# A change to a kernel

A Trainium2 kernel in raw Bass. Each change is traced through the code before it is run; then its result is given, and at the end why.

## The inputs

From the reference program:

~~~python
D_MODEL = 2048
BATCH = 1
SEQ = 256
DEPTH = 1
N_HEADS = 16
HEAD_DIM = 128
ATTN_WIDTH = N_HEADS * HEAD_DIM
MOBA_BLOCK = 256
MOBA_TOPK = 3
Q_CHUNK = 64
CONV_WIDTH = 1024
CONV_KERNEL = 31
D_FF = 5632
LN_EPS = 1e-5
DN_ALPHA = (2 * DEPTH) ** 0.25
DN_BETA = (8 * DEPTH) ** -0.25
IN_SPLITS = [ATTN_WIDTH, ATTN_WIDTH, ATTN_WIDTH, 2 * CONV_WIDTH, D_MODEL, D_MODEL]
IN_COLS = sum(IN_SPLITS)
kernel_name = "moba_conformer_gated_hybrid_deepnorm"
_drawn_inputs = setup_inputs
def setup_inputs(seed: int = 0) -> dict:
    key = jax.random.key(seed)
    ks = jax.random.split(key, 24)
    f32 = jnp.float32
    nrm = lambda k, shape, s: jax.random.normal(k, shape, f32) * s
    gain = lambda k, n: 1.0 + nrm(k, (DEPTH, n), 0.02)
    bias = lambda k, n: nrm(k, (DEPTH, n), 0.02)
    return {
        "x": jax.random.normal(ks[0], (BATCH, SEQ, D_MODEL), f32),
        "ln1_g": gain(ks[1], D_MODEL), "ln1_b": bias(ks[2], D_MODEL),
        "ffn1_wg": nrm(ks[3], (DEPTH, D_MODEL, D_FF), D_MODEL ** -0.5),
        "ffn1_wu": nrm(ks[4], (DEPTH, D_MODEL, D_FF), D_MODEL ** -0.5),
        "ffn1_wd": nrm(ks[5], (DEPTH, D_FF, D_MODEL), DN_BETA * D_FF ** -0.5),
        "w_in": nrm(ks[6], (DEPTH, D_MODEL, IN_COLS), D_MODEL ** -0.5),
        "conv_dw": nrm(ks[7], (DEPTH, CONV_KERNEL, 1, CONV_WIDTH), CONV_KERNEL ** -0.5),
        "conv_db": bias(ks[8], CONV_WIDTH),
        "conv_ln_g": gain(ks[9], CONV_WIDTH), "conv_ln_b": bias(ks[10], CONV_WIDTH),
        "w_conv_out": nrm(ks[11], (DEPTH, CONV_WIDTH, D_MODEL), DN_BETA * CONV_WIDTH ** -0.5),
        "w_attn_out": nrm(ks[12], (DEPTH, ATTN_WIDTH, D_MODEL), DN_BETA * ATTN_WIDTH ** -0.5),
        "w_out": nrm(ks[13], (DEPTH, D_MODEL, D_MODEL), DN_BETA * D_MODEL ** -0.5),
        "ln2_g": gain(ks[14], D_MODEL), "ln2_b": bias(ks[15], D_MODEL),
        "ffn2_wg": nrm(ks[16], (DEPTH, D_MODEL, D_FF), D_MODEL ** -0.5),
        "ffn2_wu": nrm(ks[17], (DEPTH, D_MODEL, D_FF), D_MODEL ** -0.5),
        "ffn2_wd": nrm(ks[18], (DEPTH, D_FF, D_MODEL), DN_BETA * D_FF ** -0.5),
        "ln3_g": gain(ks[19], D_MODEL), "ln3_b": bias(ks[20], D_MODEL),
    }
def setup_inputs(seed=0):
    import zlib
    import numpy as np
    out = dict(_drawn_inputs(seed))
    spreads = {}
    factors = {'ln1_g': 2.681,
     'ln1_b': 2.69,
     'conv_db': 8.0,
     'conv_ln_g': 160.699,
     'conv_ln_b': 168.867,
     'ln2_g': 2.757,
     'ln2_b': 2.718,
     'ln3_g': 24.644,
     'ln3_b': 24.365}
    for name, (base, spread) in spreads.items():
        noise = np.random.default_rng([zlib.crc32(name.encode()), seed]).standard_normal(out[name].shape)
        drawn = base * np.exp(spread * noise) if base else spread * noise
        out[name] = __import__('jax').numpy.asarray(drawn.astype(out[name].dtype))
    for name, factor in factors.items():
        out[name] = (out[name] * factor).astype(out[name].dtype)
    return out
~~~

## The kernel

This version passes the check below. Parts that the changes do not touch are left out, as marked.

~~~python
from contextlib import ExitStack
import numpy as np
import concourse.bass as bass
from concourse import mybir
F32 = mybir.dt.float32
F32R = mybir.dt.float32r
ACT = mybir.ActivationFunctionType
ALU = mybir.AluOpType
AX_X = mybir.AxisListType.X
P = 128
D = 2048
T = 256
TT = T // P
FF = 5632
H = 16
DH = 128
# ... lines 17 to 22 left out
COLS = 512
UK = 2
# ... lines 25 to 31 stand in the diff
KF = FF // P
UF = KF // UK
KC = CC // P
UC = KC // UK
NFF = FF // COLS
ND = D // COLS
BLK = COLS // P
HG = 4
NG = H // HG
NORM_ORDER = ((0, 0), (0, 1), (1, 0), (1, 1), (0, 2), (0, 3), (1, 2), (1, 3))
SC = 3 * P
STEP = 32
QD = P // STEP
GK = 4
# ... lines 46 to 50 left out
A11, A21, A12, A22, S1, S2, S3, S4 = range(8)
BX, BY, BZ, BW = range(4)
# ... lines 53 to 78 stand in the diff
        self.at, self.first, self.load_at, self.row_no, self.sum_no, self.tail = {}, {}, {}, {}, {}, []
        self.order, self.freed, self.begin, self.rows_end = [], [], [], []
        n = rows = sums = 0
        for f in range(2):
# ... lines 83 to 85 left out
                self.load_at[f, 0, g] = len(self.order)
                self.load(f, "gu"[g // PIECES], 0, g % PIECES, n + g)
# ... lines 88 to 97 stand in the diff
                    else:
                        j, c = rows_of(b)[name]
                        self.load(f, "d", c, j, self.at[f, b, last])
# ... lines 101 to 114 left out
    def load(self, f, matrix, chunk, piece, last):
        self.order.append((f, matrix, chunk, piece))
        self.freed.append(last)
    def slots(self):
        where, wait, count, seen = [], [], [], [0] * SLOTS
# ... lines 120 to 126 stand in the diff
                count.append(seen[x])
                free[x] = self.freed[k]
# ... lines 129 to 150 left out
        earlier = sum(self.raw(k) == s for k in range(j))
# ... lines 152 to 163 left out
    conv_in = Segment(None, 4 * UD, 4, 1)
# ... lines 165 to 171 left out
def build(nc, stream, groups, xT, x, ln, conv_ln, conv_w, conv_b, consts, out):
    conv_in, first_q, heads, gates, attn_out, conv_out, mix_out = segments()
    G = Groups()
# ... lines 175 to 178 left out
    with ctx:
# ... lines 180 to 194 left out
        res = place("res", [P, TT, D])
# ... lines 196 to 200 left out
        at = [x_at]
# ... lines 202 to 205 left out
        xF_hi = ffn("xF_hi", [P, 8, 2 * GK, P], F32R)
# ... lines 207 to 210 left out
        hT_hi = ffn("hT_hi", [P, 2 * BLK, T], F32R)
        hT_lo = ffn("hT_lo", [P, 2 * BLK, T], F32R)
# ... lines 213 to 216 left out
        c_sb = ffn("c_sb", [P, TT, COLS])
# ... lines 218 to 220 left out
        act_sb = place("act_sb", [P, TT, COLS])
        h_in = place("h_in", [P, TT, QD, BLK, STEP], at=act_at)
        ident = place("ident", [P, P])
        stats = place("stats", [P, TT, ND, 6])
        mv = place("mv", [P, TT, 2])
# ... lines 226 to 234 left out
        ln_gb = {0: place("ln1_gb", [P, 2, D], at=more_at)}
        ln_gb[2] = ln_gb[0]
        at = [hid_at]
# ... lines 238 to 255 left out
        ln_gb[1] = place("ln2_gb", [P, 2, D], at=x_at + 4 * S1 * 2 * GK * P)
# ... lines 257 to 260 left out
        acc = ctx.enter_context(nc.psum_tensor("acc", [P, 4, COLS], F32))
        tb = ctx.enter_context(nc.psum_tensor("tb", [P, 4, COLS], F32))
        def sem(name):
            return ctx.enter_context(nc.semaphore(name))
# ... lines 265 to 280 left out
        g_used = sem("g_used")
# ... lines 282 to 286 left out
        emptied = sem("emptied")
# ... lines 288 to 292 left out
        gated_ffn = sem("gated_ffn")
        upped = sem("upped")
        multiplied = sem("multiplied")
# ... lines 296 to 303 stand in the diff
        ident_loaded = sem("ident_loaded")
        gb_loaded = sem("gb_loaded")
# ... lines 306 to 310 left out
        var_ready = sem("var_ready")
        rstd_ready = sem("rstd_ready")
# ... lines 313 to 334 left out
        b_ln1 = 0
# ... lines 336 to 350 left out
        def wait_lo(engine, n):
            if n < HALVES:
                engine.wait_ge(half_lo, 2 * (n + 1))
            else:
# ... lines 355 to 366 stand in the diff
            n = ((A11, A12), (A21, A22))[t][p // 2]
            blocks = slice(GK * (p % 2), GK * (p % 2 + 1))
            return xF_hi[:, n, blocks], xF_lo[:, n, blocks]
        def source(f, b, name):
            return g_raw[slot_of[G.load_at[f, b, name]]]
        def row_banks(b, name):
# ... lines 373 to 380 stand in the diff
        bank_sets = (acc, tb)
        def f32(ap):
            return ap.bitcast(F32)
# ... lines 384 to 475 left out
        def _(act):
# ... lines 477 to 520 left out
            def g_split(n, source):
                if n >= RING:
                    act.wait_ge(g_used, n - RING + 1)
                if N1 <= n < N1 + RING:
                    act.wait_ge(unit_used, max(u for u in range(mix_out.unit(ND - 1, UD)) if (u + SPLIT0) % SPLIT // 2 == n % RING) + 1)
                act.activation(g_hi[:, n % RING], source[:], ACT.Copy).then_inc(g_hi_ready, 1)
            def loaded(k):
                act.wait_ge(g_loaded[slot_of[k]], 16 * loads_before(k))
            def silu(f, b):
                act.wait_ge(g_used, after_up(f, b))
                if ups(f, b):
                    act.wait_ge(h_lo, TT * ups(f, b))
                for t in range(TT):
# ... lines 534 to 540 stand in the diff
                    act.wait_ge(s_made, 4 * f + n + 1)
                    act.activation(xF_hi[:, s_n], raw_F[:, s_n], ACT.Copy).then_inc(x_hi, 1)
# ... lines 543 to 551 left out
            def split_loaded(f, b, name, load):
                loaded(G.load_at[f, b, load])
                split(f, b, name, load)
            def split_sum(f, b, name, load, total):
                act.wait_ge(t_ready, G.sum_no[f, b, total])
                split(f, b, name, load)
            def seed(f, b, name):
                j, c = rows_of(b)[name]
                if name == "D1" or (name == "D4" and b == 1):
                    if b > 1:
                        act.wait_ge(upped, TT * ((NFF - 1) * f + b - 1))
                    else:
                        act.wait_ge(multiplied, TT * ups(f, 0) + TT)
# ... lines 565 to 571 stand in the diff
                    act.wait_ge(ln_ready, 18)
                for t, bank in enumerate(row_banks(b, name)):
                    act.activation(bank, res[:, t, c * COLS:(c + 1) * COLS], ACT.Copy,
                                   scale=1.0 if j else ALPHA).then_inc(seeded, 1)
            def empty(f, b, name):
                j, c = rows_of(b)[name]
                act.wait_ge(g_used, G.at[f, b, name] + 1)
                for t, bank in enumerate(row_banks(b, name)):
                    act.activation(res[:, t, c * COLS:(c + 1) * COLS], bank, ACT.Copy).then_inc(emptied, 1)
            def fork(f, b, dst, src, behind):
# ... lines 582 to 588 stand in the diff
                X, Y, Z, W = (tb[:, bank] for bank in (BX, BY, BZ, BW))
                split_loaded(f, b, "P1", "qa")
                split_sum(f, b, "P5", "qa", "T1")
# ... lines 592 to 611 left out
            def full_block(f, b):
                X, Y, Z, W = (bank_sets[b % 2][:, bank] for bank in (BX, BY, BZ, BW))
# ... lines 614 to 643 left out
                split_loaded(f, b, "P2a", "ga")
                split_loaded(f, b, "P2b", "gb")
                seed(f, b, "D4")
# ... lines 647 to 693 stand in the diff
            for q, blocks in enumerate((slice(0, 2), slice(2, 4), slice(4, 8))):
                act.wait_ge(x_loaded[q], 16)
                act.activation(xF_hi[:, A11:A21 + 1, blocks], x_stage[:, blocks].rearrange("p k (t n) -> p t k n", t=TT),
                               ACT.Copy).then_inc(x_hi, 1)
                for h in ((0,), (1,), (2, 3))[q]:
                    two = slice(2 * (h % 2), 2 * (h % 2) + 2)
                    act.wait_ge(half_loaded[h], 16)
                    act.activation(g_hi[:, h // 2, two], g_raw[slot_of[h // 2]][:, two], ACT.Copy).then_inc(half_hi, 1)
            for p in (2, 3):
                act.wait_ge(x_loaded[p + 1], 16)
                for t in range(TT):
                    act.activation(piece(p, t)[0], x_stage[:, GK * p:GK * (p + 1), t * P:(t + 1) * P],
                                   ACT.Copy).then_inc(x_hi, 1)
# ... lines 707 to 718 left out
            def conv_ahead(n):
                hi(conv_in, 0, *((0, 1, 2, 3), (4,), (5,), (6,), (7,))[n])
# ... lines 721 to 826 left out
        def _(dve):
            steps = [0]
            pieces_done = [0]
            def lo(seg, i, *units):
                for j in units:
                    dve.wait_ge(hi_ready, seg.unit(i, j) + 1)
                    s = seg.split(j)
                    dve.tensor_tensor(w_lo[:, s], raw[:, seg.raw(j)], f32(w_hi[:, s]),
                                      ALU.subtract).then_inc(lo_ready, 1)
# ... lines 836 to 840 left out
            def block_lo(dst, hi_part, bank, done):
                dve.wait_ge(lhs_hi, done)
                dve.tensor_tensor(dst, tb[:, bank].rearrange("p (b n) -> p b n", b=BLK), f32(hi_part),
                                  ALU.subtract).then_inc(lhs_lo, 1)
# ... lines 845 to 856 left out
            def lo_group(f, b, name, load):
                g_lo_of(G.at[f, b, name], source(f, b, load))
# ... lines 859 to 878 left out
            def up_rows(f, b, t):
                bank, n = ((BZ, 2), (BW, 3))[t]
                behind = ("P3b", "P5b")[t] if is_full(b) else ("P3", "u3")[t]
                dve.wait_ge(forked, forks(f, b, n))
                dve.wait_ge(g_used, G.at[f, b, behind] + 1)
                dve.tensor_tensor(c_sb[:, t], bank_sets[b % 2][:, bank], c_sb[:, t], ALU.subtract).then_inc(upped, 1)
            def hidden_lo(f, b):
                for t in range(TT):
                    dve.wait_ge(h_hi, TT * ups(f, b) + t + 1)
                    dve.tensor_tensor(by_step(hT_lo, b, t), h_in[:, t], f32(by_step(hT_hi, b, t)),
                                      ALU.subtract).then_inc(h_lo, 1)
            def half_sums_before(f, b):
                qa, ra, ua = (source(f, b, name) for name in ("qa", "ra", "ua"))
                load_done(f, b, "ra")
                split_done(f, b, "P1")
                add(qa, qa, ra)
                load_done(f, b, "ua")
                dve.wait_ge(t_ready, G.sum_no[f, b, "T1"])
                add(ra, ra, ua)
            def second_half_sum(f, b):
                qa = source(f, b, "qa")
                split_done(f, b, "P5")
                add(qa, qa, source(f, b, "ua"))
            def fourth_half_sum(f, b):
                qa = source(f, b, "qa")
                split_done(f, b, "P6")
                load_done(f, b, "ga")
                add(qa, qa, source(f, b, "ga"))
# ... lines 907 to 928 left out
            def full_block(f, b):
                qa, qb, ra, ua, ub, gb = (source(f, b, name) for name in ("qa", "qb", "ra", "ua", "ub", "gb"))
# ... lines 931 to 960 left out
                lo_group(f, b, "P2a", "ga")
                up_rows(f, b, 0)
                lo_group(f, b, "P2b", "gb")
# ... lines 964 to 1014 stand in the diff
                    x11, x21 = (x_stage[:, 0:2 * GK, t * P:(t + 1) * P] for t in range(TT))
                    x12, x22 = (x_stage[:, 2 * GK:4 * GK, t * P:(t + 1) * P] for t in range(TT))
# ... lines 1017 to 1027 left out
            def factor_lo(f, n):
                s_n = (S1, S3, S2, S4)[n]
                dve.wait_ge(x_hi, 7 + 4 * f + n + 1)
                dve.tensor_tensor(xF_lo[:, s_n], raw_F[:, s_n], f32(xF_hi[:, s_n]), ALU.subtract).then_inc(x_lo, 1)
# ... lines 1032 to 1038 left out
                        else:
                            factor_lo(f, m)
# ... lines 1041 to 1049 stand in the diff
                dve.scalar_tensor_tensor(out=res[:, t, cols], in0=res[:, t, cols], scalar=ALPHA, in1=acc[:, t],
                                         op0=ALU.mult, op1=ALU.add).then_inc(acc_out[0], 1)
            def row_stats(t, c, cols, use):
                dve.wait_ge(acc_out[0], 2 * use + t + 1)
                return dve.bn_stats(stats[:, t, c], res[:, t, cols])
            def finish_stats(t, last, groups):
                dve.wait_ge(ln_step, step(last))
# ... lines 1057 to 1063 stand in the diff
                pieces_done[0] += len(pieces)
# ... lines 1065 to 1071 stand in the diff
                    dve.wait_ge(ln_step, mark)
                    dve.scalar_tensor_tensor(out=res[:, t, cols], in0=act_sb[:, p % 2], scalar=rstd[:, t],
                                             in1=gb[:, 1, cols], op0=ALU.mult, op1=ALU.add).then_inc(ln_ready, 1)
            last_cols = slice((ND - 1) * COLS, D)
            def norm(n, b0, ahead, last_rows, dst):
                gb = ln_gb[n]
                def piece_lo(m):
                    t, p = NORM_ORDER[m]
                    hi_part, lo_part = dst(p, t)
# ... lines 1081 to 1091 stand in the diff
                dve.wait_ge(rstd_ready, rs[0] + 2)
                norm_pieces(1, (0, 1), gb)
                piece_lo(2)
# ... lines 1095 to 1103 left out
                ahead(4)
                norm_pieces(1, (3,), gb)
# ... lines 1106 to 1122 stand in the diff
                return row_stats(t, ND - 1, last_cols, use)
            rs = [0]
            def rows_before(seg, i, u0, ahead, between):
                cols = bass.ds(COLS * (i - 1), COLS)
# ... lines 1127 to 1134 left out
            for q, blocks in enumerate((slice(0, 2), slice(2, 4), slice(4, 8))):
                dve.wait_ge(x_hi, q + 1)
                dve.tensor_tensor(xF_lo[:, A11:A21 + 1, blocks], x_stage[:, blocks].rearrange("p k (t n) -> p t k n", t=TT),
                                  f32(xF_hi[:, A11:A21 + 1, blocks]), ALU.subtract).then_inc(x_lo, 1)
                for h in ((0,), (1,), (2, 3))[q]:
                    two = slice(2 * (h % 2), 2 * (h % 2) + 2)
                    dve.wait_ge(half_hi, h + 1)
                    dve.tensor_tensor(g_lo[:, h // 2, two], g_raw[slot_of[h // 2]][:, two],
                                      f32(g_hi[:, h // 2, two]), ALU.subtract).then_inc(half_lo, 1)
            for p in (2, 3):
                for t in range(TT):
                    dve.wait_ge(x_hi, 3 + 2 * (p - 2) + t + 1)
                    dve.tensor_tensor(piece(p, t)[1], x_stage[:, GK * p:GK * (p + 1), t * P:(t + 1) * P],
# ... lines 1148 to 1159 stand in the diff
                    tile_full(conv_in, 0, c, last, t)
                    dve.tensor_tensor(act_sb[:, t], act_sb[:, t], acc[:, 2 + t], ALU.mult).then_inc(acc_out[1], 1)
# ... lines 1162 to 1289 left out
            with dve.Fori(1, ND) as i:
                rows_before(mix_out, i, u0_mix, lambda: lo(mix_out, i, 0, 1, 2, 3), lambda: None)
# ... lines 1292 to 1323 stand in the diff
            def add_from_hbm(f, b, onto, name, ready):
                k = G.load_at[f, b, name]
# ... lines 1326 to 1332 stand in the diff
                    hidden_out(f, b)
                    hidden_in(f, b)
# ... lines 1335 to 1341 left out
            for n in range(4 * TT):
                if n == 3 * TT:
                    round_trips(1)
                pool.wait_ge(var_ready, n + 1)
# ... lines 1346 to 1348 left out
        def _(pe):
            def product(out_ap, x, k, rows, s, b, begin, end):
                cols = slice(b * COLS, (b + 1) * COLS)
# ... lines 1352 to 1379 left out
            def rows_out(seg, u0, x, behind_last, tail):
                g = groups_of(seg.n)
                with pe.Fori(1, ND) as i:
                    chunk(seg, i - 1, 0, seg.n, 0, x, i + (u0 - 1), groups=g[-tail:])
                    chunk(seg, i, 0, seg.n, 0, x, i + u0, groups=g[:-tail])
                chunk(seg, ND - 1, 0, seg.n, 0, x, u0 + ND - 1, groups=[range(g[-tail][0], seg.n)], after=behind_last)
# ... lines 1386 to 1400 left out
            def product_group(f, b, name, bank, factor, half=0, begin=False):
                n = G.at[f, b, name]
                wait_lo(pe, n)
                for blk in range(GK):
                    mm = mm3(bank, xF_hi[:, factor, GK * half + blk], xF_lo[:, factor, GK * half + blk], n, blk,
                             begin and blk == 0, blk == GK - 1)
                mm.then_inc(g_used, 1)
            def plain_group(f, b, name, banks, p, second=None):
                n = G.at[f, b, name]
                wait_lo(pe, n)
                for t in range(TT):
                    if t and second:
                        second()
                    for blk in range(GK):
                        mm = mm3(banks[t], piece(p, t)[0][:, blk], piece(p, t)[1][:, blk], n, blk, False, blk == GK - 1)
                mm.then_inc(g_used, 1)
            def plain_half(f, use, ready, after):
                n = G.first[f, 0] + PIECES * use
                banks = (acc[:, BZ], acc[:, BW]) if use else (acc[:, 0], acc[:, 1])
                for pair in ((0, 1), (2, 3)):
                    for t in range(TT):
                        if f and use == 0 and pair[0] == 0:
                            pe.wait_ge(acc_out[0], TT * (u0_mix + ND - 1) + t + 1)
                        for p in pair:
                            if t == 0 and not (f == 0 and use == 0 and p < HALVES):
                                wait_lo(pe, n + p)
                            for half in range(2):
# ... lines 1428 to 1431 left out
                                for blk in (2 * half, 2 * half + 1):
                                    mm = mm3(banks[t], piece(p, t)[0][:, blk], piece(p, t)[1][:, blk], n + p, blk,
                                             p == 0 and blk == 0, p == PIECES - 1 and blk == GK - 1)
                                if t == 1 and half == 1:
                                    mm.then_inc(g_used, 1)
                                if (2 * p + half, t) in after:
                                    after[(2 * p + half, t)]()
            def wait_fork(f, b, n):
                pe.wait_ge(forked, forks(f, b, n))
            def wait_empty(f, b, name):
                pe.wait_ge(emptied, TT * (G.row_no[f, b, name] + 1))
            def down_tile(n, bank, j, t, begin, end, after={}):
                for blk in range(GK):
                    cols = slice(t * P, (t + 1) * P)
# ... lines 1446 to 1453 stand in the diff
                n, (j, c) = G.at[f, b, name], rows_of(b)[name]
                wait_lo(pe, n)
                pe.wait_ge(h_lo, TT * ups(f, j) + TT)
                for t, bank in enumerate(row_banks(b, name)):
                    pe.wait_ge(seeded, TT * G.row_no[f, b, name] + t + 1)
                    mm = down_tile(n, bank, j, t, False, True)
                mm.then_inc(g_used, 1)
            def first_block(f):
                b = 1
                X, Y, Z, W = (tb[:, bank] for bank in (BX, BY, BZ, BW))
# ... lines 1464 to 1479 left out
            def full_block(f, b):
                X, Y, Z, W = (bank_sets[b % 2][:, bank] for bank in (BX, BY, BZ, BW))
# ... lines 1482 to 1500 left out
                product_group(f, b, "P4a", X, A22, 0)
                product_group(f, b, "P2a", Y, A12, 0)
# ... lines 1503 to 1555 stand in the diff
            def ffn(f, ready, after, behind):
                plain_half(f, 0, ready, after)
                if f:
                    pe.wait_ge(acc_out[1], 2 * u1_end)
                plain_half(f, 1, {}, {})
                pe.wait_ge(x_lo, 11 + 4 * f)
# ... lines 1562 to 1570 stand in the diff
                pe.wait_ge(ln_ready, r0 + n + 1)
                if b0 or n >= 4:
# ... lines 1573 to 1585 left out
            def first_turn():
                pe.wait_ge(ident_loaded, 16)
# ... lines 1588 to 1591 left out
            def turn_conv(n):
                for t in range(TT):
                    pe.wait_ge(acc_out[1], 2 * n + t + 1)
                    if n == 1:
# ... lines 1596 to 1601 stand in the diff
            chunk(conv_in, 0, 3 * UD, UD, 1, xT, 1)
            chunk(first_q, 0, 0, UD, 0, xT, u0_q, after={(3, 0): lambda: turn_conv(1)})
            pe.wait_ge(ch_ready, 4)
            with pe.Fori(0, NG) as g:
# ... lines 1606 to 1624 left out
                def outputs():
                    pe.wait_ge(pT_ready, HG * g + HG)
                    for h in range(HG):
                        o = tb[:, h // 2, (h % 2) * T:(h % 2 + 1) * T]
                        cols = slice(h * DH, (h + 1) * DH)
                        pe.matmul(o, vt[:, 0, cols], pT[:, h, 0:T], start=True, stop=False)
                        mm = pe.matmul(o[:, P:T], vt[:, 1, cols], pT[:, h, T:SC], start=False, stop=True)
# ... lines 1632 to 1725 left out
~~~

## The check

Each version is built for the chip and then run in the instruction-level simulator with its race detector on. The run must end, and the outputs must be finite and agree with the reference within bounds. A version can fail by a data race, a semaphore race, a deadlock, NaN or inf, wrong values, a read of memory that it has not written, or a refusal by the build. The simulator fills memory that was never written with NaN and refuses most reads of bytes that still belong to an earlier tile.

## Change 1, to the kernel above

~~~diff
--- before.py
+++ after.py
@@ -25,7 +25,7 @@
 UNIT = UK * COLS
 RAW = 4
 SPLIT = 8
-SPLIT0 = 4
+SPLIT0 = 2
 GROUP = 4
 KD = D // P
 UD = KD // UK
@@ -53,26 +53,25 @@
 FULL = ("P1a", "P1b", "D1", "D2", "P5a", "P5b", "P6a", "P3a", "P6b", "P3b", "P7a", "P7b", "D3", "P4a", "P2a", "P2b",
         "D4", "P4b")
 FIRST = ("P1", "P5", "P2", "u1", "P6", "u3", "P7", "P3", "g1", "D3", "P4", "g3", "D4")
-LAST = ("P1", "D1", "P5", "P2", "u1", "P6", "u3", "P7", "P3", "g1", "P4", "g3")
 HALF_SOURCE = {"P1": "qa", "P5": "qa", "P6": "qa", "P4": "qa", "P7": "ra", "P3": "ua", "P2": "ga", "u1": "rb", "u3": "ub",
                "g1": "qb", "g3": "gb"}
 FULL_LOADS = {"qa": "P4a", "qb": "P4b", "ra": "P7a", "D1": "D1", "ua": "P3a", "D2": "D2", "rb": "P7b", "ub": "P3b",
               "D3": "D3", "gb": "P2b", "ga": "P2a", "D4": "D4"}
 FIRST_LOADS = {"qa": "P4", "ra": "P7", "ua": "P3", "ga": "u3", "rb": "u1", "ub": "u3", "qb": "g1", "D3": "D3", "gb": "g3",
                "D4": "D4"}
-LAST_LOADS = {"qa": "P4", "ra": "P7", "D1": "D1", "ua": "P3", "ga": "u3", "rb": "u1", "ub": "u3", "qb": "g1", "gb": "g3"}
 WEIGHTS = {"qa": ("g", 0), "qb": ("g", 1), "ga": ("g", 2), "gb": ("g", 3), "ra": ("u", 0), "rb": ("u", 1), "ua": ("u", 2),
            "ub": ("u", 3)}
 FULL_SUMS = ("T1a", "T3a", "T2a", "T2b", "T4b")
 HALF_SUMS = ("T1", "T3", "T2", "T4")
-TAIL = ((8, 3), (9, 0), (9, 1), (9, 2), (10, 0), (10, 1), (10, 2), (9, 3), (10, 3))
+TAIL = ((9, 0), (9, 1), (10, 0), (10, 1), (10, 2), (10, 3))
+TAIL_SEEDS = ((0, 0), (0, 1), (1, 0), (1, 1), (2, 0), (3, 0), (2, 1), (3, 1))
 def is_full(b):
-    return 2 <= b < NFF - 1
+    return 2 <= b < NFF
 def rows_of(b):
     if b == 1:
         return {"D3": (0, 0), "D4": (0, 1)}
     if b == NFF - 1:
-        return {"D1": (b - 2, 2)}
+        return {"D1": (b - 2, 2), "D2": (b - 2, 3), "D3": (b - 1, 2), "D4": (b - 1, 3)}
     return {"D1": (b - 2, 2), "D2": (b - 2, 3), "D3": (b - 1, 0), "D4": (b - 1, 1)}
 class Groups:
     def __init__(self):
@@ -88,10 +87,10 @@
             n += PLAIN
             for b in range(1, NFF):
                 self.first[f, b] = n
-                groups = FIRST if b == 1 else LAST if b == NFF - 1 else FULL
+                groups = FIRST if b == 1 else FULL
                 for g, name in enumerate(groups):
                     self.at[f, b, name] = n + g
-                for name, last in (FIRST_LOADS if b == 1 else LAST_LOADS if b == NFF - 1 else FULL_LOADS).items():
+                for name, last in (FIRST_LOADS if b == 1 else FULL_LOADS).items():
                     self.load_at[f, b, name] = len(self.order)
                     if name in WEIGHTS:
                         self.load(f, WEIGHTS[name][0], b, WEIGHTS[name][1], self.at[f, b, last])
@@ -120,7 +119,7 @@
         for f in range(2):
             free = {x: n - SLOTS for n, x in enumerate((4, 5, 0, 1, 2, 3) if f else (0, 1, 4, 5, 2, 3))}
             for k in range(self.begin[f][1], self.begin[f + 1][1]):
-                x = min(free, key=lambda y: free[y])
+                x = min((4, 5) if not f and k >= self.begin[1][1] - 2 else free, key=lambda y: free[y])
                 where.append(x)
                 wait.append(free[x] if free[x] >= 0 else None)
                 seen[x] += 1
@@ -296,8 +295,10 @@
         squared = sem("squared")
         h_hi = sem("h_hi")
         h_lo = sem("h_lo")
-        rows_done = sem("rows_done")
-        row0_full = sem("row0_full")
+        rows_full = sem("rows_full")
+        tail_seeded = sem("tail_seeded")
+        tail_out = sem("tail_out")
+        h_turned = sem("h_turned")
         hid_out = [sem(f"hid_out{t}") for t in range(TT)]
         hid_in = [sem(f"hid_in{t}") for t in range(TT)]
         res_loaded = sem("res_loaded")
@@ -355,12 +356,12 @@
                 engine.wait_ge(g_lo_ready, lo_count(n))
         def ups(f, b):
             return NFF * f + b
-        def rows_count(f, c):
-            return TT * (ND * f + c + 1)
         def forks(f, b, n):
             return 4 * ((NFF - 1) * f + b - 1) + n + 1
         def fulls(f, b):
-            return 16 * ((NFF - 3) * f + b - 1)
+            return 16 * ((NFF - 2) * f + b - 1)
+        def trips(f, b):
+            return (NFF - 1) * f + b
         def after_up(f, b):
             return G.tail[f] if b == NFF - 1 else G.first[f, b + 1]
         def piece(p, t):
@@ -373,8 +374,13 @@
             z = name in ("D1", "D4")
             banks = bank_sets[(b - 1) % 2]
             return [banks[:, bank] for bank in ((BZ, BW) if z else (BX, BY))]
-        def tail_banks(c):
-            return [(tb, tb, acc, acc)[c][:, 2 * (0, 1, 0, 1)[c] + t] for t in range(TT)]
+        def tail_bank(c, t):
+            return (tb if c < 2 else acc)[:, 2 * t + c % 2]
+        def last_turn(t):
+            return acc[:, (BY, BX)[t]].rearrange("p (b n) -> p b n", b=BLK)
+        def last_hidden(tensor, t):
+            n = BLK * ((NFF - 1) % 2)
+            return tensor[:, n:n + BLK, t * P:(t + 1) * P]
         def by_step(tensor, b, t):
             n = BLK * (b % 2)
             return tensor[:, n:n + BLK, t * P:(t + 1) * P].rearrange("p b (a n) -> p a b n", a=QD)
@@ -534,7 +540,7 @@
                     act.activation(act_sb[:, t], bank_sets[b % 2][:, t if b == 0 else (BY, BX)[t]], ACT.Silu).then_inc(gated_ffn, 1)
             def hidden_hi(f, b):
                 for t in range(TT):
-                    act.wait_ge(hid_in[t], 16 * QD * (ups(f, b) + 1))
+                    act.wait_ge(hid_in[t], 16 * QD * (trips(f, b) + 1))
                     act.activation(by_step(hT_hi, b, t), h_in[:, t], ACT.Copy).then_inc(h_hi, 1)
             def factors_hi(f):
                 for n, s_n in enumerate((S1, S3, S2, S4)):
@@ -565,7 +571,7 @@
                 elif name == "D2" or b == 1:
                     act.wait_ge(gated_ffn, TT * ups(f, b - 1) + TT)
                 else:
-                    act.wait_ge(emptied, TT * (G.row_no[f, b, {"D3": "D2", "D4": "D1"}[name]] + 1))
+                    act.wait_ge(emptied, TT * (G.row_no[f, b, "D1" if name == "D4" and b < NFF - 1 else "D2"] + 1))
                 if j == 0 and f == 0:
                     act.wait_ge(res_loaded, 16)
                 if j == 0 and f == 1:
@@ -582,7 +588,7 @@
                 act.wait_ge(g_used, G.at[f, b, behind] + 1)
                 act.activation(dst, src, ACT.Copy).then_inc(forked, 1)
             def save(f, b, t, behind):
-                act.wait_ge(hid_out[t], 16 * ups(f, b))
+                act.wait_ge(hid_out[t], 16 * trips(f, b))
                 fork(f, b, c_sb[:, t], bank_sets[b % 2][:, BX], behind)
             def first_block(f):
                 b = 1
@@ -647,47 +653,48 @@
                 split_loaded(f, b, "D4", "D4")
                 empty(f, b, "D3")
                 split_sum(f, b, "P4b", "qb", "T4b")
-            def last_block(f):
+            def silu_last(f, t):
                 b = NFF - 1
-                X, Y, Z, W = (acc[:, bank] for bank in (BX, BY, BZ, BW))
-                split_loaded(f, b, "P1", "qa")
-                seed(f, b, "D1")
-                split_loaded(f, b, "D1", "D1")
-                empty(f, b - 1, "D4")
-                split_sum(f, b, "P5", "qa", "T1")
-                silu(f, b - 1)
-                split_loaded(f, b, "P2", "ga")
-                fork(f, b, Y, X, "P1")
-                split_loaded(f, b, "u1", "rb")
-                empty(f, b, "D1")
-                split_sum(f, b, "P6", "qa", "T2")
-                act.wait_ge(emptied, TT * (G.row_no[f, b - 1, "D4"] + 1))
-                fork(f, b, Z, W, "P5")
-                split_loaded(f, b, "u3", "ub")
-                split_sum(f, b, "P7", "ra", "T3")
-                split_loaded(f, b, "P3", "ua")
-                save(f, b, 0, "P6")
-                split_loaded(f, b, "g1", "qb")
-                hidden_hi(f, b - 1)
-                split_sum(f, b, "P4", "qa", "T4")
-                save(f, b, 1, "P7")
-                split_loaded(f, b, "g3", "gb")
+                act.wait_ge(g_used, G.at[f, b, ("P2b", "P4b")[t]] + 1)
+                act.wait_ge(h_lo, TT * ups(f, b))
+                act.activation(act_sb[:, t], bank_sets[b % 2][:, (BY, BX)[t]], ACT.Silu).then_inc(gated_ffn, 1)
+            def hidden_hi_last(f):
+                for t in range(TT):
+                    act.wait_ge(h_turned, TT * f + t + 1)
+                    act.activation(last_hidden(hT_hi, t), last_turn(t), ACT.Copy).then_inc(h_hi, 1)
+            def seed_last(f, first, last):
+                for c, t in TAIL_SEEDS[first:last]:
+                    act.activation(tail_bank(c, t), res[:, t, c * COLS:(c + 1) * COLS], ACT.Copy).then_inc(tail_seeded, 1)
             def tail(f):
                 b = NFF - 1
-                for g in range(len(TAIL)):
+                def split_tail(g):
                     k = G.load_at[f, "tail", g]
                     loaded(k)
                     g_split(G.tail[f] + g, g_raw[slot_of[k]])
-                    if g == 2:
-                        silu(f, b)
-                    if g == 4:
-                        hidden_hi(f, b)
+                silu_last(f, 0)
+                split_tail(0)
+                split_tail(1)
+                empty(f, b, "D4")
+                act.wait_ge(emptied, TT * G.rows_end[f])
+                seed_last(f, 0, 4)
+                split_tail(2)
+                silu_last(f, 1)
+                split_tail(3)
+                hidden_hi_last(f)
+                split_tail(4)
+                act.wait_ge(h_lo, TT * ups(f, b) + TT)
+                act.wait_ge(upped, TT * ((NFF - 1) * f + b))
+                seed_last(f, 4, 8)
+                split_tail(5)
+                if f == 0:
+                    for c in (2, 3):
+                        act.wait_ge(rows_full, ND * f + c + 1)
+                        act.activation(res[:, 0, c * COLS:(c + 1) * COLS], tail_bank(c, 0), ACT.Copy).then_inc(tail_out, 1)
             def ffn(f):
                 plain_block_rest(f)
                 first_block(f)
-                for b in range(2, NFF - 1):
+                for b in range(2, NFF):
                     full_block(f, b)
-                last_block(f)
                 tail(f)
             def loads_before(k):
                 return slot_count[k] - sum(slot_of[h] == slot_of[k] for h in range(HALVES))
@@ -964,51 +971,35 @@
                 lo_group(f, b, "D4", "D4")
                 up_rows(f, b, 1)
                 lo_group(f, b, "P4b", "qb")
-            def last_block(f):
+            def gate_last(f, t):
                 b = NFF - 1
-                lo_group(f, b, "P1", "qa")
-                lo_group(f, b, "D1", "D1")
-                half_sums_before(f, b)
-                lo_group(f, b, "P5", "qa")
-                second_half_sum(f, b)
-                gate_rows(f, b - 1)
-                lo_group(f, b, "P2", "ga")
-                lo_group(f, b, "u1", "rb")
-                lo_group(f, b, "P6", "qa")
-                fourth_half_sum(f, b)
-                lo_group(f, b, "u3", "ub")
-                lo_group(f, b, "P7", "ra")
-                lo_group(f, b, "P3", "ua")
-                lo_group(f, b, "g1", "qb")
-                hidden_lo(f, b - 1)
-                lo_group(f, b, "P4", "qa")
-                up_rows(f, b, 0)
-                lo_group(f, b, "g3", "gb")
-                up_rows(f, b, 1)
-            def rows_out(f, c):
-                cols = slice(c * COLS, (c + 1) * COLS)
-                dve.wait_ge(g_used, G.tail[f] + TAIL.index((NFF - 1, c)) + 1)
-                for t in range(TT):
-                    add_to_rows(f, c, t)
-                for t in range(TT):
-                    dve.wait_ge(rows_done, rows_count(f, c) - TT + t + 1)
-                    dve.bn_stats(stats[:, t, c], res[:, t, cols])
-            def add_to_rows(f, c, t):
-                cols = slice(c * COLS, (c + 1) * COLS)
-                dve.wait_ge(emptied, TT * G.rows_end[f])
-                dve.tensor_tensor(res[:, t, cols], res[:, t, cols], tail_banks(c)[t], ALU.add).then_inc(rows_done, 1)
+                dve.wait_ge(gated_ffn, TT * ups(f, b) + t + 1)
+                dve.wait_ge(upped, TT * ((NFF - 1) * f + b - 1) + t + 1)
+                dve.scalar_tensor_tensor(out=act_sb[:, t], in0=act_sb[:, t], scalar=0.5, in1=c_sb[:, t],
+                                         op0=ALU.mult, op1=ALU.mult).then_inc(multiplied, 1)
+            def hidden_lo_last(f):
+                for t in range(TT):
+                    dve.wait_ge(h_hi, TT * ups(f, NFF - 1) + t + 1)
+                    dve.tensor_tensor(last_hidden(hT_lo, t), last_turn(t), f32(last_hidden(hT_hi, t)),
+                                      ALU.subtract).then_inc(h_lo, 1)
             def tail(f):
-                b = NFF - 1
-                for g in range(len(TAIL)):
+                def lo_tail(g):
                     g_lo_of(G.tail[f] + g, g_raw[slot_of[G.load_at[f, "tail", g]]])
-                    if g == 2:
-                        gate_rows(f, b)
-                    if g == 4:
-                        hidden_lo(f, b)
-                for c in range(ND - 1):
-                    if f == 0 and c == ND - 2:
-                        lo(conv_in, 0, 0, 1)
-                    rows_out(f, c)
+                gate_last(f, 0)
+                lo_tail(0)
+                lo_tail(1)
+                lo_tail(2)
+                gate_last(f, 1)
+                lo_tail(3)
+                hidden_lo_last(f)
+                lo_tail(4)
+                lo_tail(5)
+            def stats_last(f, t, c):
+                if t == 0:
+                    dve.wait_ge(rows_full, ND * f + c + 1)
+                else:
+                    dve.wait_ge(g_used, G.tail[f] + 2 + c + 1)
+                return dve.bn_stats(stats[:, t, c], tail_bank(c, t))
             def factor_sum(f, n):
                 m = 4 * f
                 if f == 0:
@@ -1041,9 +1032,8 @@
             def ffn(f):
                 plain_block_rest(f)
                 first_block(f)
-                for b in range(2, NFF - 1):
+                for b in range(2, NFF):
                     full_block(f, b)
-                last_block(f)
                 tail(f)
             def add_rows(t, cols, seg, i, uses):
                 tile_full(seg, i, 0, seg.n - 1, t)
@@ -1057,7 +1047,7 @@
                 done = step(dve.bn_aggr(mv[:, t], stats[:, t, 0:groups].rearrange("p a b -> p (a b)")))
                 dve.wait_ge(ln_step, done)
                 dve.tensor_scalar(var_eps[:, t], mv[:, t, 1:2], EPS, None, ALU.add).then_inc(var_ready, 1)
-            def norm_pieces(t, pieces, gb):
+            def norm_pieces(t, pieces, gb, source=None):
                 marks = []
                 if pieces_done[0]:
                     dve.wait_ge(ln_ready, pieces_done[0])
@@ -1065,7 +1055,8 @@
                 for p in pieces:
                     cols = slice(p * COLS, (p + 1) * COLS)
                     marks.append(step(dve.scalar_tensor_tensor(
-                        out=act_sb[:, p % 2], in0=res[:, t, cols], scalar=mv[:, t, 0:1], in1=gb[:, 0, cols],
+                        out=act_sb[:, p % 2], in0=source(p, t) if source else res[:, t, cols], scalar=mv[:, t, 0:1],
+                        in1=gb[:, 0, cols],
                         op0=ALU.subtract, op1=ALU.mult)))
                 for p, mark in zip(pieces, marks):
                     cols = slice(p * COLS, (p + 1) * COLS)
@@ -1081,11 +1072,9 @@
                     block_lo(lo_part, hi_part, 2 * t + p % 2, b0 + m + 1)
                 ahead(0)
                 finish_stats(0, last_rows(0), ND)
-                ahead(5)
                 dve.wait_ge(gb_loaded, 32 * (n + 1))
                 dve.wait_ge(rstd_ready, rs[0] + 1)
                 norm_pieces(0, (0, 1), gb)
-                ahead(6)
                 piece_lo(0)
                 finish_stats(1, last_rows(1), ND)
                 piece_lo(1)
@@ -1106,17 +1095,6 @@
                 piece_lo(6)
                 piece_lo(7)
                 rs[0] += 2
-            def ffn_last_rows(f):
-                def last_rows(t):
-                    c = ND - 1
-                    if t == 0:
-                        dve.wait_ge(row0_full, f + 1)
-                    else:
-                        dve.wait_ge(g_used, G.tail[f] + len(TAIL))
-                    add_to_rows(f, c, t)
-                    dve.wait_ge(rows_done, rows_count(f, c) - TT + t + 1)
-                    return dve.bn_stats(stats[:, t, c], res[:, t, last_cols])
-                return last_rows
             def mix_last_rows(t):
                 use = u0_mix + ND - 1
                 add_rows(t, last_cols, mix_out, ND - 1, use)
@@ -1148,12 +1126,48 @@
                                       f32(piece(p, t)[0]), ALU.subtract).then_inc(x_lo, 1)
                 g_lo_of(p, g_raw[slot_of[p]])
             ffn(0)
-            def conv_ahead(n):
-                lo(conv_in, 0, *((), (4,), (5,), (6,), (7,), (2,), (3,))[n])
+            def norm_first(gb):
+                def piece_lo(m):
+                    t, p = NORM_ORDER[m]
+                    hi_part, lo_part = to_xT(p, t)
+                    block_lo(lo_part, hi_part, 2 * t + p % 2, b_ln1 + m + 1)
+                last = [stats_last(0, 0, c) for c in range(ND)][-1]
+                finish_stats(0, last, ND)
+                dve.wait_ge(gb_loaded, 32)
+                dve.wait_ge(rstd_ready, rs[0] + 1)
+                norm_pieces(0, (0, 1), gb, tail_bank)
+                lo(conv_in, 0, 0, 1)
+                stats_last(0, 1, 0)
+                stats_last(0, 1, 1)
+                stats_last(0, 1, 2)
+                piece_lo(0)
+                lo(conv_in, 0, 2)
+                piece_lo(1)
+                finish_stats(1, stats_last(0, 1, 3), ND)
+                lo(conv_in, 0, 3)
+                dve.wait_ge(rstd_ready, rs[0] + 2)
+                norm_pieces(1, (0,), gb, tail_bank)
+                norm_pieces(1, (1,), gb, tail_bank)
+                piece_lo(2)
+                dve.wait_ge(tail_out, 2)
+                norm_pieces(0, (2,), gb)
+                piece_lo(3)
+                lo(conv_in, 0, 4)
+                norm_pieces(0, (3,), gb)
+                piece_lo(4)
+                lo(conv_in, 0, 5)
+                norm_pieces(1, (2,), gb, tail_bank)
+                piece_lo(5)
+                lo(conv_in, 0, 6)
+                norm_pieces(1, (3,), gb, tail_bank)
+                lo(conv_in, 0, 7)
+                piece_lo(6)
+                piece_lo(7)
+                rs[0] += 2
             def to_xT(p, t):
                 blocks, cols = slice(BLK * p, BLK * (p + 1)), slice(t * P, (t + 1) * P)
                 return xT_hi[:, blocks, cols], xT_lo[:, blocks, cols]
-            norm(0, b_ln1, conv_ahead, ffn_last_rows(0), to_xT)
+            norm_first(ln_gb[0])
             def conv_value(c, last, use):
                 for t in range(TT):
                     dve.wait_ge(acc_out[0], 2 * use + t + 1)
@@ -1292,32 +1306,35 @@
                 lo(mix_out, i, 4, 5, 6, 7)
             n2, k2 = G.first[1, 0], G.load_at[1, 0, 0]
             def up_ahead(n):
-                for g in ((0, 1), (2,), (), (3,), (), (), ())[n]:
+                for g in ((0, 1), (2,), (), (3,), ())[n]:
                     g_lo_of(n2 + g, g_raw[slot_of[k2 + g]])
             norm(1, b_ln2, up_ahead, mix_last_rows, piece)
             ffn(1)
-            last_rows = ffn_last_rows(1)
-            finish_stats(0, last_rows(0), ND)
+            gb = ln_gb[2]
+            finish_stats(0, [stats_last(1, 0, c) for c in range(ND)][-1], ND)
             dve.wait_ge(gb_loaded, 96)
             dve.wait_ge(rstd_ready, rs[0] + 1)
-            norm_pieces(0, (0, 1), ln_gb[2])
-            finish_stats(1, last_rows(1), ND)
-            norm_pieces(0, (2, 3), ln_gb[2])
+            norm_pieces(0, (0, 1), gb, tail_bank)
+            stats_last(1, 1, 0)
+            norm_pieces(0, (2, 3), gb, tail_bank)
+            stats_last(1, 1, 1)
+            stats_last(1, 1, 2)
+            finish_stats(1, stats_last(1, 1, 3), ND)
             dve.wait_ge(rstd_ready, rs[0] + 2)
-            norm_pieces(1, (0, 1), ln_gb[2])
-            norm_pieces(1, (2, 3), ln_gb[2])
+            norm_pieces(1, (0, 1), gb, tail_bank)
+            norm_pieces(1, (2, 3), gb, tail_bank)
         @block.gpsimd
         def _(pool):
             nc.gpsimd.memset(minus_half[:], -0.5).then_inc(half_ready, 1)
             pool.wait_ge(half_ready, 1)
             def hidden_out(f, b):
                 for t in range(TT):
-                    pool.wait_ge(squared, TT * ups(f, b) + t + 1)
+                    pool.wait_ge(squared, TT * trips(f, b) + t + 1)
                     pool.dma_start(bounce[t].rearrange("a p c b n -> (a p) (c b n)"),
                                  h_sq[:, t].rearrange("p c b n -> p (c b n)")).then_inc(hid_out[t], 16)
             def hidden_in(f, b):
                 for t in range(TT):
-                    pool.wait_ge(hid_out[t], 16 * (ups(f, b) + 1))
+                    pool.wait_ge(hid_out[t], 16 * (trips(f, b) + 1))
                     for c in range(QD):
                         pool.dma_start(h_in[STEP * c:STEP * (c + 1), t].rearrange("p a b n -> p a (b n)"),
                                      bounce[t, :, :, c].rearrange("a p b n -> p a (b n)")).then_inc(hid_in[t], 16)
@@ -1326,7 +1343,7 @@
                 pool.dma_start(out=source(f, b, onto)[:].rearrange("p k n -> p (k n)"), in_=groups[k],
                                accum_op=ALU.add).then_inc(ready, 16)
             def round_trips(f):
-                for b in range(NFF):
+                for b in range(NFF - 1):
                     if is_full(b + 1):
                         pool.wait_ge(g_lo_ready, lo_count(G.at[f, b + 1, "P1b"]))
                         add_from_hbm(f, b + 1, "qb", "rb", t1b_ready)
@@ -1446,8 +1463,6 @@
                     mm = mm3(bank, hT_hi[:, BLK * (j % 2) + blk, cols], hT_lo[:, BLK * (j % 2) + blk, cols], n, blk,
                              begin and blk == 0, end and blk == GK - 1)
                     if blk in after:
-                        if blk == GK - 1:
-                            mm.then_inc(g_used, 1)
                         after[blk]()
                 return mm
             def row_group(f, b, name):
@@ -1503,53 +1518,36 @@
                 product_group(f, b, "P2b", Y, A12, 1)
                 row_group(f, b, "D4")
                 product_group(f, b, "P4b", X, A22, 1)
-            def last_block(f):
-                b = NFF - 1
-                X, Y, Z, W = (acc[:, bank] for bank in (BX, BY, BZ, BW))
-                wait_empty(f, b - 1, "D3")
-                product_group(f, b, "P1", X, A11, begin=True)
-                row_group(f, b, "D1")
-                wait_empty(f, b - 1, "D4")
-                product_group(f, b, "P5", W, S1, begin=True)
-                wait_fork(f, b, 0)
-                product_group(f, b, "P2", Y, A12)
-                wait_fork(f, b, 1)
-                plain_group(f, b, "u1", (Z, W), 1)
-                product_group(f, b, "P6", X, S2)
-                plain_group(f, b, "u3", (Z, W), 3)
-                wait_fork(f, b, 2)
-                product_group(f, b, "P7", X, S3)
-                product_group(f, b, "P3", Z, S4)
-                plain_group(f, b, "g1", (Y, X), 1, lambda: wait_fork(f, b, 3))
-                product_group(f, b, "P4", X, A22)
-                plain_group(f, b, "g3", (Y, X), 3)
+            def turn_hidden(f, t):
+                pe.wait_ge(ident_loaded, 16)
+                pe.wait_ge(multiplied, TT * ups(f, NFF - 1) + t + 1)
+                for n in range(BLK):
+                    mm = pe.transpose(last_turn(t)[:, n], act_sb[:, t, n * P:(n + 1) * P], ident[:])
+                mm.then_inc(h_turned, 1)
             def tail(f, behind):
                 n, b = G.tail[f], NFF - 1
-                pe.wait_ge(upped, TT * ((NFF - 1) * f + b))
-                for g, (j, c) in enumerate(TAIL[:-2]):
-                    wait_lo(pe, n + g)
-                    if (j, c) == (b - 1, 0):
-                        pe.wait_ge(gated_ffn, TT * ups(f, b - 1) + TT)
-                    if (j, c) == (b - 1, 1):
-                        wait_empty(f, b, "D1")
-                    if (j, c) == (b - 1, 2):
-                        pe.wait_ge(gated_ffn, TT * ups(f, b) + TT)
-                    if (j, c) == (b, 0):
-                        pe.wait_ge(h_lo, TT * ups(f, b) + TT)
-                    for t, bank in enumerate(tail_banks(c)):
-                        mm = down_tile(n + g, bank, j, t, g < 4, j == b)
-                    mm.then_inc(g_used, 1)
-                m = n + len(TAIL) - 2
-                bank0, bank1 = tail_banks(ND - 1)
-                wait_lo(pe, m)
-                down_tile(m, bank0, b - 1, 0, False, False)
-                wait_lo(pe, m + 1)
-                down_tile(m + 1, bank0, b, 0, False, True).then_inc(row0_full, 1)
-                down_tile(m, bank1, b - 1, 1, False, False).then_inc(g_used, 1)
-                if behind:
-                    down_tile(m + 1, bank1, b, 1, False, True, {1: behind[0], GK - 1: behind[1]})
-                else:
-                    down_tile(m + 1, bank1, b, 1, False, True).then_inc(g_used, 1)
+                for c in range(2):
+                    wait_lo(pe, n + c)
+                    for t in range(TT):
+                        pe.wait_ge(tail_seeded, len(TAIL_SEEDS) * f + TAIL_SEEDS.index((c, t)) + 1)
+                        mm = down_tile(n + c, tail_bank(c, t), b - 1, t, False, False)
+                        if t == 1:
+                            mm.then_inc(g_used, 1)
+                        if c == 0:
+                            turn_hidden(f, t)
+                pe.wait_ge(h_lo, TT * ups(f, b) + TT)
+                m = n + 2
+                for t in range(TT):
+                    for c in range(ND):
+                        if t == 0:
+                            wait_lo(pe, m + c)
+                        if c >= 2:
+                            pe.wait_ge(tail_seeded, len(TAIL_SEEDS) * f + TAIL_SEEDS.index((c, t)) + 1)
+                        if t == 1 and c == ND - 1 and behind:
+                            behind[0]()
+                            down_tile(m + c, tail_bank(c, t), b, t, False, True, {1: behind[1]}).then_inc(g_used, 1)
+                        else:
+                            down_tile(m + c, tail_bank(c, t), b, t, False, True).then_inc(g_used if t else rows_full, 1)
             def fill(bank):
                 pe.matmul(bank, xF_hi[:, 0, 0], xF_hi[:, 0, 0:GK].rearrange("p k n -> p (k n)"), start=True, stop=True,
                           skip_group_check=True)
@@ -1562,9 +1560,8 @@
                 fill(tb[:, BY])
                 fill(tb[:, BZ])
                 first_block(f)
-                for b in range(2, NFF - 1):
+                for b in range(2, NFF):
                     full_block(f, b)
-                last_block(f)
                 tail(f, behind)
             def turn_piece(n, r0, b0):
                 t, p = NORM_ORDER[n]
@@ -1596,6 +1593,7 @@
                         pe.wait_ge(ch_ready, t + 1)
                     turn_act(t, t)
             after, ready = turns_behind(0, b_ln1)
+            pe.wait_ge(tail_out, 2)
             chunk(conv_in, 0, 0, UD, 0, xT, u0_conv, after=after, ready=ready)
             chunk(conv_in, 0, UD, UD, 1, xT, 0)
             chunk(conv_in, 0, 2 * UD, UD, 0, xT, u0_conv + 1, after={(3, 0): lambda: turn_conv(0)})
~~~

### Trace

1. The hunks, in order.
 - `SPLIT0` 4 to 2: the `w_hi` ring position of the conv units against the `g_hi` ring.
 - `LAST` and its loads are gone. `TAIL` has six groups, `TAIL_SEEDS` is new, `is_full` and `rows_of` cover b = 10.
 - `slots`: the last two loads of f = 0 take slots 4 or 5.
 - Semaphores `rows_full`, `tail_seeded`, `tail_out`, `h_turned` replace `rows_done` and `row0_full`. `fulls` and `trips` recount.
 - `tail_bank`, `last_turn`, `last_hidden`: all eight banks of `acc` and `tb`.
 - ACT: `hidden_hi`, `seed` and `save` waits; new `silu_last`, `hidden_hi_last`, `seed_last`, `tail`.
 - DVE: `gate_last`, `hidden_lo_last`, `stats_last`, `norm_first`, PSUM sources for `norm_pieces`.
 - Pool: ten round trips instead of eleven.
 - PE: `turn_hidden`, the new `tail`, and a `tail_out` wait before conv.

2. Group counts. NFF = 5632/512 = 11. Before, with PLAIN = 8: 8 + 13 + 8*18 + 12 + 9 = 186. Now: 8 + 13 + 9*18 + 6 = 189. The expression `(u + SPLIT0) % SPLIT // 2 == n % RING` pairs two units with a group slot, so the ring has 4. Before, 186 % 4 = 2 and SPLIT0 // 2 = 2. Now 189 % 4 = 1 and SPLIT0 // 2 = 1. The constants agree.

3. Is each down product done once at the end? At b = 9: (7,2), (7,3), (8,0), (8,1). At b = 10: (8,2), (8,3), (9,2), (9,3). The tail has (9,0), (9,1), (10,0) to (10,3). None is missing or doubled. At b = 10, D3 reads res columns 2, which D1 wrote, and D4 reads columns 3, which D2 wrote. Both seeds wait for `emptied` of D2, which comes after D1. That closes it.

4. Slots. For the last two loads, `min` over (4, 5) takes one, then `free[x] = self.freed[k]` raises it to a tail group, so the second takes the other. Each carries its wait on the previous user.

5. Round trips. `squared` and `hid_out` now run for b = 0 to 9 only. With f = 1, b = 1, `save` waits for 16*11, ten trips of f = 0 plus one. `hidden_hi(f, b)` waits for 16*QD*(10f + b + 1), which matches. `h_hi` and `h_lo` still get eleven pairs per f, because `hidden_hi_last` and `hidden_lo_last` supply the eleventh. The rest of `gate_rows` is left out.

6. Can the last gate overwrite live data? `silu_last(f, 0)` reads acc bank BY after P2b, its last product, and t = 1 reads BX after P4b. It waits for `h_lo` of 2*(11f+10), so `h_in`, which shares act_at, is read out. `gate_last` waits for `upped` of 2*(10f+9)+t+1, which is block 10 exactly. `turn_hidden` waits for `multiplied` of 2*(11f+10)+t+1, after the silu read. No race here.

7. Bank ownership in the tail. `tail_bank(c, t)` gives tb 0, 2 for c = 0; tb 1, 3 for c = 1; acc 0, 2 for c = 2; acc 1, 3 for c = 3. `last_turn(0)` is acc 1 and `last_turn(1)` is acc 0. `seed_last(f, 0, 4)` follows the wait on `emptied` of all rows. `seed_last(f, 4, 8)` follows `h_lo` of 2*(11f+10)+2, so acc 0 and 1 are read out, and `upped` of 2*(10f+10), so acc 2 and 3 are too. The bytes are ordered.

8. Are the written-bits right for these seeds? The tail runs `down_tile(m + c, tail_bank(c, t), b, t, False, True)`, so no matmul starts a group: it adds only where the bit is set. The Trainium skill's page "PSUM — Partial Sum Buffer" states that ScalarE writes neither set nor clear the bits, and that an unset bit makes the matmul overwrite.
 - tb 0 to 3: the last PE writes were the row groups D1 to D4 of block 10, full 512-column accumulating writes. Any matmul write sets its columns, so all bits are set and the seeds of c = 0, 1 survive.
 - acc 2 and 3: the last writes are full-width products of block 10. Bits are set, so c = 2, 3 at t = 1 survive.
 - acc 0 and 1: the last writes are those of `turn_hidden`.

9. `turn_hidden` for t = 0 issues `pe.transpose(last_turn(t)[:, n], act_sb[:, t, n * P:(n + 1) * P], ident[:])` for n = 0, 1, 2, 3, each writing 128 fp32 columns of acc 1. No start argument is given. A transpose is a matmul in transpose mode, and one that starts its own group clears the bits of the whole 2 KiB bank before setting its own 128 columns. The page notes that four transposes packed in one bank, all with that flag, are fine because nothing accumulates. After n = 0, columns 0 to 127 are set. After n = 1, only 128 to 255. After n = 3, only 384 to 511. Acc 0 ends the same way for t = 1.

10. Does anything set the bits again before the row products? `fill` writes a full bank with `start=True`, and `ffn` calls it for tb BY and BZ, ahead of the forked copies there. `tail` calls no such fill. Between `h_turned` and the products there are only ACT and DVE reads of acc 0 and 1 and the ACT seeds. At t = 0, c = 2 the first matmul into acc 0 finds columns 0 to 383 clear and overwrites the seed. Later matmuls add. Column block 384 to 511 keeps it. Acc 1, c = 3, behaves alike.

11. Effect: row tile 0 loses res columns 1024 to 1407 and 1536 to 1919, which hold ALPHA*x and the down products of blocks 0 to 9. Only block 10 remains. All values are finite and written. `stats_last` and `norm_pieces` then use them, in both feed-forwards, so the layer norm of 128 rows is wrong.

12. Remaining places. `g_used` in the tail rises twice, then four times for t = 1, matching `G.tail[f] + 2 + c + 1`. `rows_full` rises four per f, matching `ND * f + c + 1`. `behind[0]` waits for `ln_ready`, which needs only row 0, so no cycle shows. tb 0 to 3 are normalised before `turn_piece` overwrites them, through `ln_ready`; acc 0 and 1 are held by `tail_out` of 2. ACT copies acc 0 and 1 while DVE may read the same banks for statistics, after the same `rows_full`. The page counts two readers as a collision on silicon; for the race detector two reads do not conflict in bytes, so this is a lesser possibility.

13. Weighing: the waits and counts close. The lost seeds happen on every schedule, provided the transpose opens its own group by default. The possible ACT/DVE same-bank read ranks below. The forecast is finite, wrong values.

Verdict before the run: it gives wrong values (chance of passing: 27 in 100).

### Result

The version failed with a data race.

~~~text
PsumBankConflict: PSUM bank conflict (core 0): Activation READ(acc) and the earlier DVE READ(acc) both use PSUM bank 0, partitions 0-31, and nothing orders them: the earlier instruction is DVE instruction #342 and engine Activation is only synchronized with DVE instructions through #338.
Prior Instruction I-4944 : DVE BNStats wait:S[rows_full]>=3 out=[dt.float32@stats_73_set+12:[[48, 128], [1, 6]]] in=[dt.float32@acc_set:[[2048, 128], [1, 512]]] 
Current Instruction I-2347 : ACT Activation wait:S[rows_full]>=3 out=[dt.float32@res_54_set+1024:[[4096, 128], [1, 512]]] in=[dt.float32@acc_set:[[2048, 128], [1, 512]], 0, 1, 0] func=ActivationFunctionType.Copy  update:S[tail_out]++1
~~~

## Trying a fix

Step 12 found this pair but set it aside: the Activation copy into `res` and DVE `BNStats` #342 both read acc bank 0 after `rows_full` >= 3. Activation knows DVE only through #338. The repair can order the `tail_out` copies behind the row 0 statistics; `var_ready` does so for both banks.

~~~diff
--- before.py
+++ after.py
@@ -688,4 +688,5 @@
                 split_tail(5)
                 if f == 0:
+                    act.wait_ge(var_ready, 1)
                     for c in (2, 3):
                         act.wait_ge(rows_full, ND * f + c + 1)
~~~

The first `var_ready` follows `bn_aggr`, which follows the four row 0 statistics, so both copies come later. DVE needs no ACT work after `split_tail(5)` to reach it, so no cycle appears. Row 1 statistics use other banks. The larger risk is the fault of steps 8 to 11: if each transpose clears the bank's bits, most of the acc 0 and 1 seeds are overwritten and the values are wrong. Chance of passing: 48 in 100.

The patched version gave wrong values.

~~~text
output 0 (1, 256, 2048): relative error 7.015e-01 (under 2e-2 is asked for); farthest at (0, 48, 1065): 4.625548839569092 for 114.59122467041016
~~~

### A second try, on top of the first

The first try removed the race; the fault of steps 8 to 11, hidden by it, now shows. The farthest element, row 48, column 1065, lies in row tile 0, c = 2, columns 1024 to 1407, whose seed goes into acc 0. `turn_hidden` issues four `pe.transpose` calls per bank, and the value fits each one opening its own group: it clears the whole bank's written-bits and sets 128 columns, so only 384 to 511 stay set. ACT writes set no bits, so `down_tile` with begin False overwrites the seed in the rest. Acc 1, c = 3, has the same slip. The repair must leave all 512 columns set without touching the seeds. A product with `ident` gives the same transposed block; starting only at n = 0 clears once, and each later block overwrites and sets its own columns. No extra fill or semaphore is needed.

~~~diff
--- before.py
+++ after.py
@@ -1524,5 +1524,6 @@
                 pe.wait_ge(multiplied, TT * ups(f, NFF - 1) + t + 1)
                 for n in range(BLK):
-                    mm = pe.transpose(last_turn(t)[:, n], act_sb[:, t, n * P:(n + 1) * P], ident[:])
+                    mm = pe.matmul(last_turn(t)[:, n], act_sb[:, t, n * P:(n + 1) * P], ident[:], start=n == 0, stop=True,
+                                   skip_group_check=True)
                 mm.then_inc(h_turned, 1)
             def tail(f, behind):
~~~

With one start per bank, the four blocks set all 512 columns, so the row products add onto the seeds in acc 0 and 1. The block values stay those of the transpose, since `ident` selects one element per sum, and `h_turned` still rises once per t. The risks are a build refusal of the float32 product form, and a further fault in the norm; each looks small. Chance of passing: 84 in 100.

The patched version passed the check.

The first run confirms that the `var_ready` wait removed the race, and the second that the product with `ident` restored the seeds. Together they cure both faults in the simulator; the version was not run on a chip. The second hunk was not run without the first. Given up are the transpose form in `turn_hidden` and an overlap: both copies now also wait for `bn_aggr` and `var_eps` of row tile 0, and the c = 2 copy for the c = 3 statistic as well. No other place to mend is printed.

## Why change 1 failed

The deciding rule for the race is the checker's, shown by the message, and the Trainium skill's "PSUM — Partial Sum Buffer" gives the same one: two engines on one bank and quadrant collide, reads against reads included. A shared `rows_full` count orders both readers behind PE and not behind each other.

The wrong values follow from the written-bits rule that step 8 takes from that page. The row banks of the passing kernel needed no seeded bits in the tail: `down_tile` was called with `g < 4` as its begin argument, and DVE added the product to `res`.

On a chip, overlapping reads raise `PSUM_COLLISION` and mostly return wrong data by that page, so harm is possible (not run). The passing kernel was safe here because only DVE read the finished tail banks, and its statistics read `res`.

The trace in hindsight. Step 12 found the very pair, then put it aside: "for the race detector two reads do not conflict in bytes". That was assumed. The detector goes by bank and quadrant, as the message shows, and the page includes two readers, as the step itself said. `act.wait_ge(rows_full, ND * f + c + 1)` beside `dve.wait_ge(rows_full, ND * f + c + 1)` showed it before the run. Step 13 then ranked it below the seeds, and its "the waits and counts close" was false for this pair.

Steps 8 to 11 describe a second fault that the race hid. They rest on the transposes opening their own groups by default, which is not printed, but the runs bear them out. With the race gone, the values were wrong, farthest in a column that step 11 lists. The patched version, which starts once per bank, passed. The verdict's wrong values were thus right for a version without the race, while the run of the change itself ended earlier.

To carry over. When a change lets a second engine read a PSUM bank directly, list the readers of that bank on every engine and find what orders those of different engines that share a quadrant, whichever semaphores release them, since two reads of one bank and quadrant conflict as well. When it seeds a bank from ScalarE or VectorE with values other than 0 and lets matmuls add to them, check that the last TensorE writes left the written-bits of all seeded columns set.
